# A change to a kernel

A Trainium2 kernel in raw Bass. Each change is traced through the code before it is run; then its result is given, and at the end why.

## The inputs

From the reference program:

~~~python
D_MODEL = 1024
BATCH = 1
SEQ = 256
DEPTH = 1
PLE_DIM = 256
CHUNK = 128
A_GROUPS = 8
A_GROUP_DIM = D_MODEL // A_GROUPS
A_WIDTH = A_GROUPS * A_GROUP_DIM
B_HEADS = 8
B_QK_DIM = 64
B_V_DIM = 2 * B_QK_DIM
B_QK_WIDTH = B_HEADS * 2 * B_QK_DIM
B_WIDTH = B_HEADS * B_V_DIM
Q_BLOCK = 128
ROPE_THETA = 10000.0
LN_EPS = 1e-5
RMS_EPS = 1e-5
DEEPNORM_ALPHA = (2 * DEPTH) ** 0.25
DEEPNORM_BETA = (8 * DEPTH) ** -0.25
IN_SIZES = (A_WIDTH, A_WIDTH, A_WIDTH, B_QK_WIDTH, B_QK_WIDTH, B_WIDTH, B_WIDTH, D_MODEL, D_MODEL)
IN_WIDTH = sum(IN_SIZES)
IN_OFFSETS = tuple(int(o) for o in np.cumsum(IN_SIZES)[:-1])
B_V_OFFSET = 3 * A_WIDTH + 2 * B_QK_WIDTH
MLA_HEADS = 8
MLA_Q_LORA = 256
MLA_KV_LORA = 128
MLA_NOPE = 64
MLA_ROPE = 32
MLA_V = 64
MLA_QK = MLA_NOPE + MLA_ROPE
MLA_WIDTH = MLA_HEADS * MLA_V
FOX_HEADS = 8
FOX_HEAD_DIM = 64
FOX_WIDTH = FOX_HEADS * FOX_HEAD_DIM
IN_COLS = MLA_Q_LORA + MLA_KV_LORA + MLA_ROPE + 3 * FOX_WIDTH + FOX_HEADS + 2 * D_MODEL
def setup_inputs(seed=0):
    out = dict(first_inputs(seed))
    for name, value in second_inputs(seed + 1).items():
        if name != "x":
            out[name + "_2"] = value
    return out
def setup_inputs(seed=0):
    import zlib
    import numpy as np
    out = dict(_drawn_inputs(seed))
    spreads = {}
    factors = {'a_ln_g': 5.131,
     'a_ln_b': 5.83,
     'a_b_s': 2.785,
     'b_lam_k1': 8.0,
     'b_lam_q2': 8.0,
     'b_subln_g': 6.486,
     'g_mix_norm_2': 3.579,
     'g_q_lat_2': 8.0,
     'g_kv_lat_2': 6.692,
     'g_final_2': 7.84,
     'g_ffn_norm_2': 2.908}
    for name, (base, spread) in spreads.items():
        noise = np.random.default_rng([zlib.crc32(name.encode()), seed]).standard_normal(out[name].shape)
        drawn = base * np.exp(spread * noise) if base else spread * noise
        out[name] = __import__('jax').numpy.asarray(drawn.astype(out[name].dtype))
    for name, factor in factors.items():
        out[name] = (out[name] * factor).astype(out[name].dtype)
    return out
~~~

## The kernel

This version passes the check below. Parts that the changes do not touch are left out, as marked.

~~~python
from contextlib import ExitStack
import concourse.bass as bass
from concourse import mybir
F32 = mybir.dt.float32
I32 = mybir.dt.int32
F32R = mybir.dt.float32r
ALU = mybir.AluOpType
ACT = mybir.ActivationFunctionType
AX = mybir.AxisListType
NS = 5
NH = 6
NE = 15
NP = 32
# ... lines 14 to 22 left out
    def wait_ge(self, sem, v):
        if self.met.get(sem.name, 0) < v:
            self.met[sem.name] = v
            self.e.wait_ge(sem, v)
class Events:
    def __init__(self, sem, names=()):
        self.sem, self.n, self.at = sem, 0, {}
# ... lines 30 to 33 left out
        self.at[name] = self.n
# ... lines 35 to 51 left out
def two_blocks(nc, D, out):
    ctx = ExitStack()
    with ctx:
        def sem(name):
            return ctx.enter_context(nc.semaphore(name))
        base = -(-nc.sbuf_base // 32) * 32
        ctx.enter_context(nc.sbuf_tensor("slab", [128, (nc.sbuf_usable_end - base) // 4 - 16], F32))
        pos = [0]
        def place(name, shape, dt=F32, at=None):
            n = 4
            for q in shape[1:]:
                n *= q
            off = pos[0] if at is None else at
            if at is None:
                pos[0] += -(-n // 32) * 32
            return nc.alloc_sbuf_tensor_at(name, shape, dt, offset=base + off)
        ident = place("ident", [128, 128])
        stri = place("stri", [128, 128])
        ones = place("ones", [128, 128])
# ... lines 71 to 73 left out
        st = place("st", [128, 256])
        modcol = place("modcol", [128, 4, 8])
        rt = place("rt", [128, 2, 512])
        gs = place("gs", [128, 2, 16])
        gsb = place("gsb", [128, 2, 16])
# ... lines 79 to 84 stand in the diff
        X0 = pos[0]
        ring = place("ring", [128, NS, 2048])
        mring = place("mring", [128, 2, 1024])
        hl = place("hl", [128, NH, 1024], F32R)
        rlo = place("rlo", [128, NS, 2048], F32R, at=X0)
        L0, L1 = (place(f"L{i}", [128, 2, 8, 256], F32R) for i in range(2))
        X1 = pos[0]
# ... lines 92 to 103 left out
        pos_att = pos[0]
        att = place("att", [128, 2, 768])
        assert base + pos[0] <= nc.sbuf_usable_end
        pL = place("pL", [128, 2, 2, 256], F32R, at=pos_att)
        K = 1024
        ring2 = place("ring2", [128, 3, 2048], at=X0)
        assert X0 + 13 * 8192 <= X1
        ht3 = place("ht3", [128, 8, 256], at=X1)
        h3hl = place("h3hl", [128, 2, 2, 1024], F32R, at=X1 + 8 * K)
        xe = place("xe", [128, 8, 512], at=X1 + 24 * K)
        yy = place("yy", [128, 2, 1024], F32R, at=X1 + 40 * K)
        sh_ = place("sh_", [128, 2, 768], at=X1 + 40 * K)
        hh = place("hh", [128, 3, 256], at=X1 + 48 * K)
        ppt = place("ppt", [128, 4, 256], F32R, at=X1 + 51 * K)
        rgt = place("rgt", [128, 2, 256], F32R, at=X1 + 55 * K)
        two = place("two", [128, 2, 128], F32R, at=X1 + 57 * K)
        rkz = place("rkz", [128, 2, 2, 64], at=X1 + 58 * K)
        gtt = place("gtt", [128, 2, 2, 64], at=X1 + 59 * K)
        pp = place("pp", [128, 2, 512], F32R, at=gbuf_at)
        slots_all = place("slots_all", [128, (X1 + 60 * K + (NE - 13) * 8192) // 4], at=0)
        place_at = [X0 // 4 + 2048 * j for j in range(13)] + \
                   [(X1 + 60 * K) // 4 + 2048 * j for j in range(NE - 13)]
        assert base + X1 + 60 * K + (NE - 13) * 8192 <= nc.sbuf_usable_end
        gfin = place("gfin", [128, 1024], at=X1 + 8 * K)
# ... lines 128 to 134 stand in the diff
        def feat(buf):
            return buf.rearrange("p m n -> p (m n)").rearrange("p (k t) -> p k t", k=8)
        def heads(buf, m, d):
            return buf[:, m, :].rearrange("p (h d) -> p h d", d=d)
        def half(c):
            return slice(512 * c, 512 * c + 512)
        def tok(m):
            return slice(128 * m, 128 * m + 128)
        def spread(ap, n):
            return ap.unsqueeze(len(ap.shape)).to_broadcast(list(ap.shape) + [n])
# ... lines 145 to 150 left out
        UA, VA, ZB, GA, GB, ZG, PL, R, XN = B(2), B(6), B(0), B(3), B(6), gbuf, B(5), B(0), B(1)
# ... lines 152 to 160 left out
        GATES, SLOT = gbuf, cols[:, 67:68]
# ... lines 162 to 260 left out
        place2 = [5] + [(len(loads) + q) % NS for q in range(NS)] + [11, 12, 6, 7, 8, 9, *range(13, NE), 10]
        loads2, at2 = [], {}
        def load2(name, k, src):
            at2[name] = len(loads2)
# ... lines 265 to 272 left out
        for E in range(0, 64, 2):
# ... lines 274 to 276 left out
            if E == 0:
                load2("sd", 2, kn(D["w_sh_down_2"], 0, 1024))
            else:
                downs(E - 2)
        downs(62)
        slot2_sem = [sem(f"slotb{j}") for j in range(NE)]
# ... lines 283 to 288 stand in the diff
        def both_slots(e_, k):
            a, b = (place_at[place2[at2[(w, e_)] % NE]] for w in "gu")
            v = slots_all[:, a + 256 * k:a + 256 * k + 256]
            return bass.AP(v.tensor, v.offset, [list(v.ap[0]), [b - a, 2], [1, 256]])
        consts_in, x_in, gb_in, gfin_in = (sem(n) for n in ("consts_in", "x_in", "gb_in", "gfin_in"))
# ... lines 294 to 306 left out
        lat_v, lat_a, lat_set, roped2, fz_v, fz_a, lf_set, fx_set = (sem(n) for n in (
            "lat_v", "lat_a", "lat_set", "roped2", "fz_v", "fz_a", "lf_set", "fx_set"))
        r2_set, sq2_a, rt2_v, rt2_a, xp_set = (sem(n) for n in ("r2_set", "sq2_a", "rt2_v", "rt2_a", "xp_set"))
        shared_in, sc_set = sem("shared_in"), sem("sc_set")
# ... lines 311 to 316 stand in the diff
        ev_a, ev_v = Events(sem("ev_a")), Events(sem("ev_v"))
        for lead in steps_of:
            for name, m in ((name, m) for m in range(2) for name in names_of[lead]):
                dve = name.rstrip("01") in BY_DVE or (name in SHARED and m == 0)
# ... lines 321 to 324 left out
        pe_aux, aux_a, aux_v, aux_p = (Events(sem(n)) for n in ("pe_aux", "aux_a", "aux_v", "aux_p"))
        aux_names, bank_no, last_in, was_in = [], {}, {}, {}
        def aux(name, by, at=None):
            pe_aux.add(name)
            {"v": aux_v, "a": aux_a, "p": aux_p}[by].add(name)
# ... lines 330 to 333 left out
        def read(name):
            ev = next(q for q in (aux_v, aux_a, aux_p) if name in q.at)
            return ev.sem, ev.at[name]
# ... lines 337 to 442 left out
        def bank(name):
            return PS[bank_no[name]]
        def was_in_bank(name):
            return was_in[name]
        th = Events(sem("th"))
# ... lines 448 to 455 left out
        def pair_of(name, m, j0, q):
            L, k0 = PAIR_TO[name]
            return L[:, q, k0 + j0:k0 + j0 + 4, tok(m)]
        def stats_at(n):
            return 16 + 16 * (n % 3)
        consts = (
            (posi[:, :], D["pos"]), (invf[:, :], row("k_invf", 48)), (cols[:, :], D["cols"]), (brd[:, :], row("small", 456)),
            (ident[:, :], D["k_mats"][:, 0]), (mneg[:, :], D["k_mats"][:, 3]), (tri[:, :], D["k_mats"][:, 1]),
            (stri[:, :], D["k_mats"][:, 2]), (iota[:, :], D["k_iota"]),
        )
        loads2_of = list(at2)
# ... lines 467 to 473 left out
        for t, halves in (step for v in steps_of.values() for step in v):
# ... lines 475 to 478 left out
            assert all(g < at_piece for g, m in halves), t
            ready_with.append(range(first, at_piece))
        wg_, wu_, wd_ = (ring2[:, q, :] for q in range(3))
        wgk_, wuk_ = (v.rearrange("p (k n) -> p k n", k=8) for v in (wg_, wu_))
# ... lines 483 to 488 stand in the diff
            return f
        def ov_sync(e):
            with e.Fori(0, 64) as i:
                e.wait_ge(ov_pe, i * 4 + 1)
                e.dma_start(wg_.rearrange("p (k n) -> p k n", k=8), D["w_exp_gate_2"][bass.ds(i, 1)]
                            .rearrange("e (p k) n -> p (e k) n", k=8)).then_inc(ov_w, 16)
                e.dma_start(wu_.rearrange("p (k n) -> p k n", k=8), D["w_exp_up_2"][bass.ds(i, 1)]
                            .rearrange("e (p k) n -> p (e k) n", k=8)).then_inc(ov_w, 16)
                e.dma_start(wdk_, D["w_exp_down_2"][bass.ds(i, 1)]
                            .rearrange("e (k p) n -> p (e k) n", p=128)).then_inc(ov_w, 16)
            e.wait_ge(ov_pe, 4 * 64 + 1)
        def ov_tensor(e):
            e.sem_inc(ov_pe, 1)
            with e.Fori(0, 64) as i:
                e.wait_ge(ov_w, i * 48 + 48)
                for m in range(2):
                    for w, o in ((wgk_, 0), (wuk_, 256)):
                        for k in range(8):
# ... lines 507 to 513 stand in the diff
                                        sh_[:, m, 256 + 128 * j:384 + 128 * j], ident[:, :])
                x.then_inc(ov_pe, 1)
                e.wait_ge(ov_act, i * 3 + 3)
                for m in range(2):
                    for c in range(2):
                        for j in range(2):
                            x = e.matmul(PS[4 + 2 * m + c][:, :],
                                         sh_[:, m, 512 + 128 * j:640 + 128 * j],
                                         wdk_[:, j, 512 * c:512 * c + 512], start=False, stop=j == 1,
                                         skip_group_check=True)
                x.then_inc(ov_pe, 1)
        def ov_scalar(e):
            with e.Fori(0, 64) as i:
                for m in range(2):
                    e.wait_ge(ov_pe, i * 4 + 2 + m)
                    e.activation(sh_[:, m, 0:256], PS[m][:, 0:256], ACT.Silu).then_inc(ov_act, 1)
# ... lines 530 to 535 stand in the diff
                    e.wait_ge(ov_act, i * 3 + 1 + m)
# ... lines 537 to 542 stand in the diff
        def _(e):
            w = Waits(e)
            def freed(i):
                kind = loads[i][0]
                if kind == "weights":
# ... lines 548 to 579 left out
            for i, (k, src) in enumerate(loads2):
                j = place2[i % NE]
                if i >= NE:
# ... lines 583 to 585 left out
                    elif name == "sd":
                        w.wait_ge(sh_pe, 1)
# ... lines 588 to 599 left out
                else:
                    w.wait_ge(pe_w, 2 * npieces)
                    if j > 12:
                        w.wait_ge(*evacuated("wp1", 1))
                        w.wait_ge(sq2_a, 4)
                        w.wait_ge(*read(("mod", 11)))
                dst = slot2(loads2_of[i])[:, 0:k * src.shape[2]].rearrange("p (a b) -> p a b", a=k)
                if loads2_of[i] == "shared":
                    dst = slot2("shared").rearrange("p (a b) -> p a b", a=8)
                    e.dma_start(dst[:, :, 0:64], WR).then_inc(shared_in, 16)
                    dst = dst[:, :, 64:256]
                e.dma_start(dst, src).then_inc(slot2_sem[i % NE], 16)
            for j in range(NE):
                w.wait_ge(slot2_sem[j], 16 * ((len(loads2) - 1 - j) // NE + 1))
# ... lines 614 to 623 stand in the diff
            w = Waits(e)
            for n, (dst, src) in enumerate(consts):
                if n == 4:
                    w.wait_ge(xt_in[1], 16)
                e.dma_start(dst, src).then_inc(consts_in, 16)
            def mod_part(q, k):
                c, acc = in_turn[q // 4], macc[:, in_turn[q // 4] % 2, :]
                v, s, n = mring[:, q % 2, half(k % 2)], cond[:, k:k + 1], 15 * (q // 4) + 2 * k
                w.wait_ge(mod_in[q % 2], 16 * (q // 2 + 1))
                if k == 0:
                    w.wait_ge(cond_a, 1)
                    if c in before_mod:
                        w.wait_ge(pe_aux.sem, pe_aux.at[("mod", before_mod[c])])
# ... lines 637 to 641 left out
            def wsT_below():
# ... lines 643 to 645 left out
                e.affine_select(out=v, in_=v, compare_op=ALU.is_ge, fill=0.0, base=0, pattern=[[0, 8], [1, 128]],
# ... lines 647 to 674 left out
            w.wait_ge(*read(("mod", 11)))
# ... lines 676 to 683 left out
            w.wait_ge(pe_aux.sem, pe_aux.at[("g", NP // 4 - 1, 7)])
            e.dma_start(gfin[:, :], row("g_final_2", 1024)).then_inc(gfin_in, 16)
        @block.tensor
        def _(e):
            w = Waits(e)
            def mm(o, l, r, start, stop):
                return e.matmul(o, l, r, start=start, stop=stop)
# ... lines 691 to 693 left out
            def take(name):
                if was_in_bank(name):
                    w.wait_ge(*read(was_in_bank(name)))
# ... lines 697 to 699 left out
            def wait_read(*names):
                for name in names:
                    w.wait_ge(*read(name))
            def wait_turned(name, groups=(0, 4)):
                for j0 in groups:
                    for m in range(2):
                        w.wait_ge(*read((name, m, j0)))
# ... lines 707 to 836 left out
            def l_ready(name):
                return lambda m, kk: w.wait_ge(*read((name, m, 4 * (kk // 4))))
# ... lines 839 to 874 left out
            def h_turn(m):
                spread_tokens("hT", m, lambda m, j: R[:, m, 128 * j:128 * j + 128], DIAG, lambda m, j0: w.wait_ge(xn_set, m + 1))
# ... lines 877 to 939 left out
            def route(b, m, ks):
                w.wait_ge(*here2("shared"))
# ... lines 942 to 950 left out
            def h3_back(m):
                turn_tokens("h3", m, lambda m, j: ht3[:, j, tok(m)], lambda m, j0: wait_read(("h3T", m, j0)))
# ... lines 953 to 1000 left out
            def turn_p(i):
# ... lines 1002 to 1004 left out
                taken(mm(b[:, :], two[:, i % 2, :], rgt[:, :, :].rearrange("p a t -> p (a t)"), True, True))
            def gate_up(i):
                b = take(("gu", i))
                s = 128 * (i % 4)
                if i == NP - 1:
                    for n, o in (("g", 0), ("u", 256)):
                        for k in range(8):
                            wait_read(("g", i // 4, k))
                            for q in range(2):
                                w.wait_ge(*here2((n, 2 * i + q)))
                                x = mm(b[64 * q:64 * q + 64, o:o + 256], xe[:, k, s + 64 * q:s + 64 * q + 64],
                                       slot2((n, 2 * i + q))[:, 256 * k:256 * k + 256], k == 0, k == 7)
                else:
                    for k in range(8):
                        wait_read(("g", i // 4, k))
                        for q in range(2):
                            w.wait_ge(*here2(("g", 2 * i + q)))
                            w.wait_ge(*here2(("u", 2 * i + q)))
                            x = mm(b[64 * q:64 * q + 64, :].rearrange("p (w n) -> p w n", w=2),
# ... lines 1024 to 1038 stand in the diff
                            x = mm(PS[4 + 2 * m + c][:, :], sh_[:, m, 512 + 128 * j:640 + 128 * j], wsd[:, j, half(c)],
                                   j == 0, False)
                x.then_inc(sh_pe, 1)
            def turn_h(i):
                b = take(("h", i))
# ... lines 1044 to 1047 left out
            def down(i):
                wait_read(("h", i))
                for c in range(2):
                    b = take(("d", i, c))
                    for j in range(2):
                        for q in range(2):
                            w.wait_ge(*here2(("d", 2 * i + q)))
                            x = mm(b[64 * q:64 * q + 64, :], hh[:, 2, 128 * j + 64 * q:128 * j + 64 * q + 64],
                                   slot2(("d", 2 * i + q))[:, 1024 * j + 512 * c:1024 * j + 512 * c + 512], j == 0, j == 1)
                    taken(x)
            def combine_both(i):
                for m in range(2):
                    combine(i, m, i == NP - 1)
# ... lines 1061 to 1068 left out
            for j in range(1, NP):
                turn_h(j - 1)
                gate_up(j)
                down(j - 1)
                if j + 1 < NP:
                    turn_p(j + 1)
                if j >= 2:
# ... lines 1076 to 1088 stand in the diff
            w = Waits(e)
            side = Side()
            def act(o, i, f, **kw):
                return e.activation(o, i, f, **kw)
            def done(name, m):
                w.wait_ge(pe_w, pe_at[(blocks[name][-1], m)])
            def aux_done(name):
                w.wait_ge(pe_aux.sem, pe_aux.at[name])
            def keep(name, dst, f, pre=None):
                for m in range(2):
                    if (name, m) in ev_a.at:
# ... lines 1100 to 1102 left out
                        act(dst(m), PS[bank_of[name] + m][:, 0:pieces[blocks[name][0]][2]], f).then_inc(ev_a.sem, 1)
# ... lines 1104 to 1122 left out
            def layer_norm():
                w.wait_ge(vln_v, 1)
                act(st[:, 68:70], st[:, 68:70], ACT.Sqrt).then_inc(vln_a, 1)
                for _ in range(4):
                    yield
            def head_norm():
                w.wait_ge(*read(("o", 7)))
                oo, sq_ = OO.rearrange("p m n -> p (m n)"), KT.rearrange("p m n -> p (m n)")
                for m in range(2):
                    c = slice(1024 * m, 1024 * m + 1024)
                    act(sq_[:, c], oo[:, c], ACT.Square).then_inc(hn_a, 1)
                    yield
                w.wait_ge(hn_v, 1)
                act(st[:, 80:96], st[:, 80:96], ACT.Sqrt).then_inc(hn_a, 1)
                for _ in range(7):
                    yield
            def probs(name, n, u, st0, scale, before):
# ... lines 1140 to 1144 left out
                for qt in range(2):
                    W = 128 * (qt + 1)
                    x = act(E[:, 128 * qt:128 * qt + W], b[:, 128 * qt:128 * qt + W], ACT.Exp,
                            bias=st[:, st0 + 4 + 2 * qt + u:st0 + 5 + 2 * qt + u], scale=scale,
                            accum_out=st[:, st0 + 2 * qt + u:st0 + 2 * qt + u + 1])
                x.then_inc(aux_a.sem, 1)
            def weights_of_head(s):
                if 1 <= s < 9:
# ... lines 1153 to 1156 left out
                    act(att[:, h % 2, 0:384], bank(("t", h))[:, 0:384], ACT.Copy).then_inc(aux_a.sem, 1)
# ... lines 1158 to 1161 left out
            def weights_of_pair(n0, s):
                n = n0 + s
                if 1 <= s < 5:
# ... lines 1165 to 1167 left out
                    act(att[:, (n - 1) % 2, 384:768], bank(("t2", n - 1, 1))[:, 0:384], ACT.Copy).then_inc(aux_a.sem, 1)
# ... lines 1169 to 1176 left out
            def project(name, dst=None, f=ACT.Copy, pre=None, at={}):
                four = len(blocks[name]) == 4
                for n, (t, _) in enumerate(steps_of[name]):
                    for g in ready_with[t]:
                        i, view, *_ = pieces[g]
                        if g < 4:
                            w.wait_ge(xt_in[g], 16)
                            act(L0[:, 0, 2 * g:2 * g + 2, :], XTF[:, 2 * g:2 * g + 2, :], ACT.Copy).then_inc(x_hi, 1)
# ... lines 1185 to 1187 left out
                        act(hi_of(g), view, ACT.Copy).then_inc(hi, 1)
# ... lines 1189 to 1207 left out
            def turned(name, dst, width=128, pre=None, groups=(0, 4)):
                for j0 in groups:
# ... lines 1210 to 1212 left out
                    act(dst[0:width, j0:j0 + 4, tok(1)],
                        bank((name, 1, j0))[0:width, :].rearrange("p (j t) -> p j t", j=4), ACT.Copy).then_inc(aux_a.sem, 1)
            def rounded(name, groups=(0, 4), tokens=(0, 1)):
                for j0 in groups:
                    for m in tokens:
                        aux_done((name, m, j0))
                        act(pair_of(name, m, j0, 0), bank((name, m, j0))[:, :].rearrange("p (j t) -> p j t", j=4),
                            ACT.Copy).then_inc(th.sem, 1)
# ... lines 1221 to 1255 left out
            act(pL[:, 0], slot(i)[:, 0:512].rearrange("p (k t) -> p k t", k=2), ACT.Copy).then_inc(p_hi, 1)
# ... lines 1257 to 1263 left out
            def ln_square(m):
                w.wait_ge(ln_v, 2 * m + 1)
                act(UA[:, m, :], R[:, m, :], ACT.Square, bias=st[:, 74 + m:75 + m],
                    accum_out=st[:, 168 + m:169 + m]).then_inc(ln_a, 1)
                w.wait_ge(ln_v, 2 * m + 2)
                act(st[:, 76 + m:77 + m], st[:, 76 + m:77 + m], ACT.Sqrt).then_inc(ln_a, 1)
            def square(m, c):
                w.wait_ge(x2_set, 2 * m + c + 1)
                act(GA[:, m, half(c)], R[:, m, half(c)], ACT.Square,
                    accum_out=st[:, 64 + 2 * m + c:65 + 2 * m + c]).then_inc(sq_a, 1)
            def square_root(m):
                w.wait_ge(rt_v, m + 1)
                act(st[:, 68 + m:69 + m], st[:, 68 + m:69 + m], ACT.Sqrt).then_inc(rt_a, 1)
            def h_round(m, j0):
                tmp = rt[:, j0 // 4, :].rearrange("p (j t) -> p j t", j=4)
                if m == 1:
# ... lines 1280 to 1282 left out
                    for j in range(4):
                        x = act(tmp[:, j, :], bank(("hT", m, j0))[:, 128 * j:128 * j + 128], ACT.Identity,
                                scale=Am[:, j0 + j:j0 + j + 1], bias=modcol[:, 0, j0 + j:j0 + j + 1])
                    x.then_inc(aux_a.sem, 1)
                w.wait_ge(*read(("hT", m, j0)))
                act(pair_of("hT", m, j0, 0), tmp, ACT.Copy).then_inc(th.sem, 1)
# ... lines 1289 to 1306 left out
            for base_ in (64, 136):
                w.wait_ge(lat_v, 1 + (base_ == 136))
                act(st[:, base_ + 4:base_ + 6], st[:, base_ + 4:base_ + 6], ACT.Sqrt).then_inc(lat_a, 1)
            def fox(name, buf):
                project(name)
                done(name, 1)
                act(heads(buf, 1, 66)[:, :, 0:64], PS[bank_of[name] + 1][:, :].rearrange("p (h d) -> p h d", d=64),
                    ACT.Copy).then_inc(ev_a.sem, 1)
# ... lines 1315 to 1317 left out
            act(FT, FT, ACT.Exp, scale=-1.0).then_inc(own_a, 1)
# ... lines 1319 to 1322 left out
            def middle():
                for c in range(2):
                    aux_done(("qu", c, 1))
                    act(QU[:, 1, 384 * c:384 * c + 384], bank(("qu", c, 1))[:, 0:384], ACT.Copy).then_inc(aux_a.sem, 1)
                for c in range(2):
# ... lines 1328 to 1330 left out
                    act(heads(V2, 1, 64)[:, 4 * c:4 * c + 4, :], s[:, :, 64:128], ACT.Copy).then_inc(aux_a.sem, 1)
# ... lines 1332 to 1345 left out
            def square2(m, c):
                w.wait_ge(r2_set, 2 * m + c + 1)
                act(B(2)[:, m, half(c)], R[:, m, half(c)], ACT.Square,
                    accum_out=st[:, 64 + 2 * m + c:65 + 2 * m + c]).then_inc(sq2_a, 1)
            def square_root2(m):
                w.wait_ge(rt2_v, m + 1)
                act(st[:, 68 + m:69 + m], st[:, 68 + m:69 + m], ACT.Sqrt).then_inc(rt2_a, 1)
            def h3_shift(m):
                aux_done(("h3T", m, 4))
                for j in range(4, 8):
                    x = act(ht3[:, j, tok(m)], bank(("h3T", m, 4))[:, 128 * (j - 4):128 * (j - 4) + 128], ACT.Identity,
                            scale=Af[:, j:j + 1], bias=modcol[:, 2, j:j + 1])
                x.then_inc(aux_a.sem, 1)
# ... lines 1359 to 1362 left out
            def h3_high(m):
                for j0 in (0, 4):
                    aux_done(("h3", m, j0))
                    act(h3hl[:, 0, m, 128 * j0:128 * j0 + 512], bank(("h3", m, j0))[:, :], ACT.Copy).then_inc(th.sem, 1)
# ... lines 1367 to 1379 left out
            act(sh_[:, :, 0:192], br[:, :, 64:256], ACT.Silu).then_inc(aux_a.sem, 1)
# ... lines 1381 to 1383 left out
            def turned_shared():
                aux_done("rT")
                act(rgt[:, 0, :], bank("rT")[:, 0:256], ACT.Copy).then_inc(aux_a.sem, 1)
                aux_done("gT")
                act(rgt[:, 1, :], bank("gT")[:, 0:256], ACT.Copy).then_inc(th_g, 1)
                for m in range(2):
                    aux_done(("sT", m))
                    act(sh_[:, m, 512:768], bank(("sT", m))[:, 0:256], ACT.Copy).then_inc(aux_a.sem, 1)
            def gathered(g):
                if g:
                    aux_done(("gu", 4 * g - 1))
                for k in range(0, 8, 2):
                    aux_done(("g", g, k))
                    act(xe[:, k, :], bank(("g", g, k))[:, :], ACT.Copy).then_inc(aux_a.sem, 1)
# ... lines 1398 to 1403 left out
            for j in range(1, NP + 1):
                aux_done(("h", j - 1))
                if j >= 2:
                    aux_done(("d", j - 2, 1))
# ... lines 1408 to 1434 stand in the diff
        @block.vector
        def _(e):
            w = Waits(e)
            side = Side()
            own = [0]
            def tt(o, a, b, op):
                return e.tensor_tensor(o, a, b, op)
            def tsc(o, a, s1, s2, op0, op1):
                return e.tensor_scalar(o, a, s1, s2, op0, op1) if op1 is not None else e.tensor_scalar(o, a, s1, None, op0)
            def stt(o, a, s, b, op0, op1):
                return e.scalar_tensor_tensor(out=o, in0=a, scalar=s, in1=b, op0=op0, op1=op1)
            def mine(x):
                own[0] += 1
                x.then_inc(own_v, 1)
            def wait_mine():
                w.wait_ge(own_v, own[0])
            def done(name, m):
                w.wait_ge(pe_w, pe_at[(blocks[name][-1], m)])
            def aux_done(name):
                w.wait_ge(pe_aux.sem, pe_aux.at[name])
            def tables(base_, pcol, fcol, nf, q):
# ... lines 1456 to 1491 left out
                tsc(r, r, 3.1415925, -3.1415925, ALU.min, ALU.max).then_inc(ang_v, 1)
# ... lines 1493 to 1498 left out
            def set_up():
# ... lines 1500 to 1512 left out
                tsc(nlam, st[:, 6:7], -LAM_INIT, None, ALU.add, None).then_inc(lam_v, 1)
# ... lines 1514 to 1572 left out
            def mod_sum(c):
# ... lines 1574 to 1586 left out
                x.then_inc(aux_v.sem, 1)
# ... lines 1588 to 1600 left out
            def maxes_of_head(s):
                if s >= 2:
                    h = s - 2
                    aux_done(("o", h))
                    e.tensor_copy(OO[:, :, 128 * h:128 * h + 128],
                                  bank(("o", h))[:, 0:256].rearrange("p (m d) -> p m d", m=2)).then_inc(aux_v.sem, 1)
                if s < 8:
                    maxes([("s", s, u) for u in range(2)], stats_at(s), 1.0)
            def probs_of_head(s):
                if s < 8:
                    st0 = stats_at(s)
                    w.wait_ge(*read(("s", s, 1)))
# ... lines 1613 to 1625 left out
            def pair(n0, s, scale):
                n = n0 + s
                if 1 <= s < 5:
# ... lines 1629 to 1631 left out
                    e.tensor_copy(att[:, (n - 1) % 2, 0:384], bank(("t2", n - 1, 0))[:, 0:384]).then_inc(aux_v.sem, 1)
                if s >= 2:
                    p = s - 2
                    st0 = stats_at(n - 2)
                    w.wait_ge(*read(("s2", n - 2, 1)))
# ... lines 1637 to 1644 left out
                    x.then_inc(aux_v.sem, 1)
# ... lines 1646 to 1650 left out
            def project(name, evac=None, at={}):
# ... lines 1652 to 1655 left out
                for n, (t, _) in enumerate(steps_of[name]):
                    for g in ready_with[t]:
                        if g < 4:
                            s = slice(2 * g, 2 * g + 2)
                            w.wait_ge(x_hi, g + 1)
                            tt(L0[:, 1, s, :], XTF[:, s, :], L0[:, 0, s, :].bitcast(F32), ALU.subtract).then_inc(x_lo, 1)
                        w.wait_ge(hi, g + 1)
                        tt(pieces[g][3], pieces[g][1], hi_of(g).bitcast(F32), ALU.subtract).then_inc(lo, 1)
# ... lines 1664 to 1678 left out
            def layer_norm(lg, lb):
# ... lines 1680 to 1693 left out
                for m in range(2):
                    stt(VA[:, m, :], VA[:, m, :], st[:, 70 + m:71 + m], lb, ALU.mult, ALU.add).then_inc(va_n, 1)
                    yield
            def head_norm():
# ... lines 1698 to 1708 left out
                tsc(ssq, ssq, 1.0 / 128, 1e-5, ALU.mult, ALU.add).then_inc(hn_v, 1)
# ... lines 1710 to 1726 left out
            def completed(name, groups=(0, 4), tokens=(0, 1)):
                for j0 in groups:
                    for m in tokens:
                        w.wait_ge(th.sem, th.at[(name, m, j0)])
                        tt(pair_of(name, m, j0, 1), bank((name, m, j0))[:, :].rearrange("p (j t) -> p j t", j=4),
                           pair_of(name, m, j0, 0).bitcast(F32), ALU.subtract).then_inc(aux_v.sem, 1)
            def turned(name, dst, width=128, pre=None):
                for j0 in (0, 4):
# ... lines 1735 to 1737 left out
                    e.tensor_copy(dst[0:width, j0:j0 + 4, tok(0)],
                                  bank((name, 0, j0))[0:width, :].rearrange("p (j t) -> p j t", j=4)).then_inc(aux_v.sem, 1)
            e.memset(ones[:, :], 1.0).then_inc(ones_set, 1)
# ... lines 1741 to 1769 left out
            for m in range(2):
                for c in range(2):
# ... lines 1772 to 1778 left out
                    x.then_inc(aux_v.sem, 1)
                w.wait_ge(*read(("sa", m, 1)))
# ... lines 1781 to 1828 left out
            def wo(c, m):
# ... lines 1830 to 1832 left out
                e.scalar_tensor_tensor(out=o, in0=PS[bank_of[f"wo{c}"] + m][:, :], scalar=1.0, in1=o, op0=ALU.mult,
                                       op1=ALU.add, accum_out=st[:, 160 + 2 * m + c:161 + 2 * m + c]).then_inc(ev_v.sem, 1)
            il = once["ln"]
            lg, lb = slot(il)[:, 0:1024], slot(il)[:, 1024:2048]
            def less_mean(m):
# ... lines 1838 to 1840 left out
                tsc(st[:, 74 + m:75 + m], st[:, 72 + m:73 + m], -1.0 / 1024, None, ALU.mult, None).then_inc(ln_v, 1)
# ... lines 1842 to 1844 left out
            def variance(m):
                w.wait_ge(ln_a, 2 * m + 1)
                tsc(st[:, 76 + m:77 + m], st[:, 168 + m:169 + m], 1.0 / 1024, 1e-5, ALU.mult, ALU.add).then_inc(ln_v, 1)
            def scale(m):
# ... lines 1849 to 1851 left out
            def scaled(m, c):
                stt(R[:, m, half(c)], XN[:, m, half(c)], st[:, 78 + m:79 + m], lb[:, half(c)], ALU.mult, ALU.add)                    .then_inc(x2_set, 1)
            def root(m, v_sem, a_sem, post):
                v = st[:, 68 + m:69 + m]
                mine(tt(v, st[:, 64 + 2 * m:65 + 2 * m], st[:, 65 + 2 * m:66 + 2 * m], ALU.add))
                wait_mine()
                tsc(v, v, 1.0 / 1024, 1e-6, ALU.mult, ALU.add).then_inc(v_sem, 1)
                w.wait_ge(a_sem, m + 1)
                post(e.reciprocal(st[:, 70 + m:71 + m], v))
            def mean_square(m, v_sem):
                v = st[:, 68 + m:69 + m]
                mine(tt(v, st[:, 64 + 2 * m:65 + 2 * m], st[:, 65 + 2 * m:66 + 2 * m], ALU.add))
                wait_mine()
                tsc(v, v, 1.0 / 1024, 1e-6, ALU.mult, ALU.add).then_inc(v_sem, 1)
            def diagonal(m):
# ... lines 1867 to 1869 left out
                tsc(DIAG(m), ident[:, :], st[:, 70 + m:71 + m], None, ALU.mult, None).then_inc(xn_set, 1)
            def h_rows(q):
                return rt[:, q, :].rearrange("p (j t) -> p j t", j=4)
            def h_shift(j0):
# ... lines 1874 to 1878 left out
                x.then_inc(aux_v.sem, 1)
            def h_low(m, j0):
                w.wait_ge(th.sem, th.at[("hT", m, j0)])
                tt(pair_of("hT", m, j0, 1), h_rows(j0 // 4), pair_of("hT", m, j0, 0).bitcast(F32), ALU.subtract)                    .then_inc(h_lo, 1)
# ... lines 1883 to 1929 left out
            for base_ in (64, 136):
# ... lines 1931 to 1936 left out
                tsc(v, v, 1e-6, None, ALU.add, None).then_inc(lat_v, 1)
# ... lines 1938 to 1952 left out
            def rope_lat():
                w.wait_ge(*read(("qu", 1, 1)))
                w.wait_ge(*read(("qu", 1, 0)))
# ... lines 1956 to 1973 left out
            tt(FZ, FZ, FT, ALU.subtract).then_inc(lf_set, 1)
            project("fk", fox_evac("fk", FK))
            for m in range(2):
# ... lines 1977 to 1980 left out
                x.then_inc(aux_v.sem, 1)
            aux_done("F")
            tsc(FL, bank("F")[:, 0:16], 8.0, None, ALU.mult, None).then_inc(aux_v.sem, 1)
            for buf, name, acc, one, sg in ((FQ, "fq", 64, 65, 1.0), (FK, "fk", 65, 64, -1.0)):
                for m in range(2):
# ... lines 1986 to 1988 left out
                    w.wait_ge(*read("F"))
# ... lines 1990 to 1995 left out
            def middle():
                for c in range(2):
                    aux_done(("qu", c, 0))
                    e.tensor_copy(QU[:, 0, 384 * c:384 * c + 384], bank(("qu", c, 0))[:, 0:384]).then_inc(aux_v.sem, 1)
                for c in range(2):
# ... lines 2001 to 2003 left out
                    e.tensor_copy(heads(V2, 0, 64)[:, 4 * c:4 * c + 4, :], s[:, :, 64:128]).then_inc(aux_v.sem, 1)
# ... lines 2005 to 2016 left out
            w.wait_ge(*read(("mod", 9)))
# ... lines 2018 to 2027 left out
            def wp(c, m):
                o, s = R[:, m, half(c)], B(2)[:, m, half(c)]
                done(f"wp{c}", m)
                tt(s, PS[bank_of[f"wp{c}"] + m][:, :], GATES[:, 0, half(c)], ALU.mult).then_inc(ev_v.sem, 1)
                w.wait_ge(*evacuated(f"wp{c}", m))
                tt(o, o, s, ALU.add).then_inc(r2_set, 1)
            def scaled_rows(m):
# ... lines 2035 to 2037 left out
                tsc(xp[:, m, :], R[:, m, :], st[:, 70 + m:71 + m], None, ALU.mult, None).then_inc(xp_set, 1)
            def h3_low(m):
                for j0 in (0, 4):
                    w.wait_ge(th.sem, th.at[("h3", m, j0)])
                    c = slice(128 * j0, 128 * j0 + 512)
                    tt(h3hl[:, 1, m, c], bank(("h3", m, j0))[:, :], h3hl[:, 0, m, c].bitcast(F32), ALU.subtract)\
                        .then_inc(aux_v.sem, 1)
            def h3_shift(m):
# ... lines 2046 to 2049 left out
                x.then_inc(aux_v.sem, 1)
# ... lines 2051 to 2125 left out
            def shared_act(m):
                w.wait_ge(silu_a, m + 1)
                tt(sh_[:, m, 0:256], sh_[:, m, 0:256], bank(("sh", m))[:, 64:320], ALU.mult).then_inc(aux_v.sem, 1)
# ... lines 2129 to 2132 left out
            tsc(RK, RK, 1.0, None, ALU.subtract, None).then_inc(rk_set, 1)
# ... lines 2134 to 2144 left out
            tsc(GT, GT, 2.5, None, ALU.mult, None).then_inc(gt_set, 1)
            w.wait_ge(gt_set, 1)
            e.tensor_copy(gtt[:, :, :, :], GT.unsqueeze(2).to_broadcast([128, 2, 2, 64])).then_inc(gt_set, 1)
            shared_act(0)
            mine(stt(GTV, RK, float(CAP), GT, ALU.is_ge, ALU.mult))
            e.tensor_reduce(st[:, 52:53], b[:, 128:192], AX.X, ALU.max).then_inc(aux_v.sem, 1)
            w.wait_ge(*read("rank"))
            e.tensor_copy(cnt[:, :], st[:, 52:53]).then_inc(cnt_set, 1)
# ... lines 2153 to 2159 left out
            def gathered(g):
                if g:
                    aux_done(("gu", 4 * g - 1))
                for k in range(1, 8, 2):
                    aux_done(("g", g, k))
                    e.tensor_copy(xe[:, k, :], bank(("g", g, k))[:, :]).then_inc(aux_v.sem, 1)
            def turned_p(i):
                aux_done(("p", i))
                b = bank(("p", i))
                if i >= 4:
                    w.wait_ge(comb, 2 * i - 6)
                mine(tsc(ppt[:, i % 4, :], b[:, 0:256], SLOT, None, ALU.is_equal, None))
                wait_mine()
                e.scalar_tensor_tensor(out=rt[:, 1, 128:384], in0=b[:, 256:512], scalar=1.0, in1=ppt[:, i % 4, :].bitcast(F32),
                                       op0=ALU.mult, op1=ALU.mult, accum_out=gslot[:, i % 3:i % 3 + 1])\
                    .then_inc(aux_p.sem, 1)
            def gated(i):
                w.wait_ge(silu_a, 2 + i + 1)
                w.wait_ge(*read(("p", i)))
                if i:
                    aux_done(("h", i - 1))
                stt(hh[:, 1, :], bank(("gu", i))[:, 256:512], gslot[:, i % 3:i % 3 + 1], hh[:, 0, :], ALU.mult,
                    ALU.mult).then_inc(aux_v.sem, 1)
            gathered(0)
            w.wait_ge(th_g, 1)
            tt(rgt[64:128, 1, :], bank("gT")[64:128, 0:256], rgt[64:128, 1, :].bitcast(F32), ALU.subtract)\
# ... lines 2186 to 2223 stand in the diff
    from concourse import mybir as mb
    from concourse.bass_utils import run_bass_kernel_spmd as run
    I = {k: np.asarray(v) for k, v in inputs.items()}
    f = np.float32
# ... lines 2228 to 2274 left out
~~~

## The check

Each version is built for the chip and then run in the instruction-level simulator with its race detector on. The run must end, and the outputs must be finite and agree with the reference within bounds. A version can fail by a data race, a semaphore race, a deadlock, NaN or inf, wrong values, a read of memory that it has not written, or a refusal by the build. The simulator fills memory that was never written with NaN and refuses most reads of bytes that still belong to an earlier tile.

## Change 1, to the kernel above

~~~diff
--- before.py
+++ after.py
@@ -79,6 +79,7 @@
         g8 = place("g8", [128, 16, 8])
         gslot = place("gslot", [128, 8])
         cnt = place("cnt", [128, 1], I32)
+        rbuf_at = pos[0]
         rbuf = place("rbuf", [128, 2, 1024])
         gbuf_at = pos[0]
         gbuf = place("gbuf", [128, 2, 1024])
@@ -128,7 +129,12 @@
         xp = place("xp", [128, 2, 1024], at=X1 + 16 * K)
         shb = place("shb", [128, 8, 320], at=X1 + 24 * K)
         fb = place("fb", [128, 2, 1024], at=X1 + 24 * K)
-        junk = place("junk", [128, 2, 1024], at=X1 + 16 * K)
+        ident2 = place("ident2", [128, 128], F32R, at=X1 + 12 * K)
+        junk = place("junk", [128, 2, 1024], at=X1 + 32 * K)
+        rhi = place("rhi", [128, 2, 1024], F32R, at=X1 + 16 * K)
+        rlo2 = place("rlo2", [128, 2, 1024], F32R, at=rbuf_at)
+        gy = [place("gy0", [128, 512], at=X1 + 58 * K), place("gy1", [128, 512], at=X1 + 60 * K + (NE - 13) * 8192)]
+        assert base + X1 + 62 * K + (NE - 13) * 8192 <= nc.sbuf_usable_end
         PS = [ctx.enter_context(nc.psum_tensor(f"ps{i}", [128, 512], F32)) for i in range(8)]
         def B(i):
             return rbuf[:, :, :] if i == 0 else bs[:, i - 1, :].rearrange("p (m n) -> p m n", m=2)
@@ -283,6 +289,9 @@
         def slot2(name):
             a = place_at[place2[at2[name] % NE]]
             return slots_all[:, a:a + 2048]
+        yy2 = place("yy2", [128, 2, 1024], F32R, at=4 * place_at[place2[at2[("g", 2 * NP - 4)] % NE]])
+        def y_of(i):
+            return yy2 if i == NP - 2 else yy
         def here2(name):
             i = at2[name]
             return slot2_sem[i % NE], 16 * (i // NE + 1)
@@ -311,6 +320,7 @@
         sel_set, gt_set, rk_set, cnt_set, silu_a, sh_v, pick, gate_set, sh_pe, comb, th_g, two_set = (sem(n) for n in (
             "sel_set", "gt_set", "rk_set", "cnt_set", "silu_a", "sh_v", "pick", "gate_set", "sh_pe", "comb", "th_g", "two_set"))
         fin_v, fin_a, root_v, root_a, res_v = (sem(n) for n in ("fin_v", "fin_a", "root_v", "root_a", "res_v"))
+        sd_set, y_lo, r_hi, r_lo, inv_v, res_a = (sem(n) for n in ("sd_set", "y_lo", "r_hi", "r_lo", "inv_v", "res_a"))
         ov_w, ov_pe, ov_act, ov_dve = (sem(n) for n in ("ov_w", "ov_pe", "ov_act", "ov_dve"))
         BY_DVE = ("ple", "ba", "bb", "wo", "om", "of", "wp")
         SHARED = ("c0", "fq", "fk", "fv")
@@ -483,6 +493,7 @@
         wdk_ = wd_.rearrange("p (k n) -> p k n", k=2)
         def over(body):
             def f(e):
+                e.wait_ge(cnt_set, 1)
                 many = e.value_load(cnt[0:1, 0:1], min_val=0, max_val=256)
                 with e.If(many > CAP):
                     body(e)
@@ -507,7 +518,7 @@
                             x = e.matmul(PS[m][:, o:o + 256], ht3[:, k, 128 * m:128 * m + 128], w[:, k],
                                          start=k == 0, stop=k == 7)
                     x.then_inc(ov_pe, 1)
-                e.wait_ge(ov_dve, i * 2 + 2)
+                e.wait_ge(ov_dve, i * 3 + 3)
                 for m in range(2):
                     for j in range(2):
                         x = e.transpose(PS[2][:, 256 * m + 128 * j:256 * m + 128 * j + 128],
@@ -530,6 +541,8 @@
                 e.wait_ge(ov_pe, i * 4 + 4)
                 e.activation(sh_[:, :, 512:768], PS[2][:, :].rearrange("p (m n) -> p m n", m=2), ACT.Copy)\
                  .then_inc(ov_act, 1)
+            e.wait_ge(ov_pe, 4 * 64 + 1)
+            e.activation(st[:, 255:256], ones[:, 0:1], ACT.Sqrt)
         def ov_vector(e):
             with e.Fori(0, 64) as i:
                 for m in range(2):
@@ -537,6 +550,9 @@
                     e.scalar_tensor_tensor(out=sh_[:, m, 256:512], in0=PS[m][:, 256:512],
                                            scalar=GTV[:, m, bass.ds(i, 1)], in1=sh_[:, m, 0:256],
                                            op0=ALU.mult, op1=ALU.mult).then_inc(ov_dve, 1)
+                e.wait_ge(ov_w, i * 48 + 48)
+                e.tensor_tensor(wdk_, wdk_, GATES[:, 1, :].unsqueeze(1).to_broadcast([128, 2, 1024]), ALU.mult)\
+                 .then_inc(ov_dve, 1)
             e.wait_ge(ov_pe, 4 * 64 + 1)
         block = ctx.enter_context(nc.Block())
         @block.sync
@@ -614,10 +630,9 @@
             w.wait_ge(comb, 2 * NP)
             w.wait_ge(aux_v.sem, aux_v.n)
             w.wait_ge(aux_a.sem, aux_a.n)
-            w.wait_ge(cnt_set, 1)
             over(ov_sync)(e)
             for m in range(2):
-                w.wait_ge(res_v, 2 * m + 1)
+                w.wait_ge(res_v, m + 1)
                 e.dma_start(out[tok(m), half(0)], fb[:, m, half(0)]).then_inc(outs[0], 16)
         @block.gpsimd
         def _(e):
@@ -1024,15 +1039,16 @@
                                    xe[:, k, s + 64 * q:s + 64 * q + 64], both_slots(2 * i + q, k), k == 0, k == 7)
                 taken(x)
             def combine(i, m, last):
-                wait_read(("p", i), ("d", i, 0), ("d", i, 1))
+                wait_read(("p", i))
                 for c in range(2):
+                    w.wait_ge(y_lo, 2 * i + c + 1)
                     for q in range(2):
-                        x = mm(PS[4 + 2 * m + c][:, :], ppt[:, i % 4, tok(m)], yy[:, q, half(c)], False, last and q == 1)
+                        x = mm(PS[4 + 2 * m + c][:, :], ppt[:, i % 4, tok(m)], y_of(i)[:, q, half(c)], False, last and q == 1)
                 x.then_inc(comb, 1)
             def shared_down():
                 wait_turned("h3")
                 wait_read("router", ("sT", 0), ("sT", 1), *(("g", 0, k) for k in range(4, 8)), *aux_names[aux_dense - 4:aux_dense], *(("mod", c) for c in MOD_SUM["end"]))
-                w.wait_ge(*here2("sd"))
+                w.wait_ge(sd_set, 1)
                 for c in range(2):
                     for m in range(2):
                         for j in range(2):
@@ -1076,13 +1092,20 @@
                     combine_both(j - 2)
                 if j % 4 == 3 and j + 1 < NP:
                     gather(j // 4 + 1)
+            def residual():
+                w.wait_ge(r_hi, 3)
+                w.wait_ge(r_lo, 2)
+                for m in range(2):
+                    for c in range(2):
+                        for r in (rhi, rlo2):
+                            mm(PS[4 + 2 * m + c][:, :], ident2[:, :], r[:, m, half(c)], False, False)
             turn_h(NP - 1)
+            down(NP - 1)
             combine_both(NP - 2)
-            down(NP - 1)
+            residual()
             combine_both(NP - 1)
             w.wait_ge(aux_v.sem, aux_v.n)
             w.wait_ge(aux_a.sem, aux_a.n)
-            w.wait_ge(cnt_set, 1)
             over(ov_tensor)(e)
         @block.scalar
         def _(e):
@@ -1408,27 +1431,39 @@
                 act(hh[:, 2, :], bank(("h", j - 1))[:, 0:256], ACT.Copy).then_inc(aux_a.sem, 1)
                 if j < NP:
                     silu(j)
+                if j == NP - 1:
+                    act(st[:, 255:256], ones[:, 0:1], ACT.Sqrt)
                 for c in range(2):
-                    aux_done(("d", j - 1, c))
-                    w.wait_ge(*((comb, 2 * j - 2) if j >= 2 else (sh_pe, 1)))
-                    act(yy[:, 0, half(c)], bank(("d", j - 1, c))[:, :], ACT.Copy).then_inc(th.sem, 1)
+                    w.wait_ge(*read(("d", j - 1, c)))
+                    if j - 1 != NP - 2:
+                        w.wait_ge(*((comb, 2 * min(j - 1, NP - 2)) if j >= 2 else (sh_pe, 1)))
+                    act(y_of(j - 1)[:, 0, half(c)], gy[c][:, :], ACT.Copy).then_inc(th.sem, 1)
                 if j % 4 == 3 and j + 1 < NP:
                     gathered(j // 4 + 1)
-            w.wait_ge(comb, 2 * NP)
-            w.wait_ge(aux_v.sem, aux_v.n)
-            w.wait_ge(cnt_set, 1)
+                if j == NP - 3:
+                    aux_done(("g", NP // 4 - 1, 7))
+                    act(ident2[:, :], ident[:, :], ACT.Copy).then_inc(r_hi, 1)
+                    for m in range(2):
+                        act(rhi[:, m, :], rbuf[:, m, :], ACT.Copy).then_inc(r_hi, 1)
             over(ov_scalar)(e)
-            act(st[:, 255:256], ones[:, 0:1], ACT.Sqrt)
-            for m in range(2):
-                for c in range(2):
-                    w.wait_ge(fin_v, 2 * m + c + 1)
-                    act(junk[:, m, half(c)], fb[:, m, half(c)], ACT.Square,
-                        accum_out=st[:, 64 + 2 * m + c:65 + 2 * m + c]).then_inc(fin_a, 1)
-            for m in range(2):
+            def square_out(m, c):
+                w.wait_ge(comb, 2 * NP - 1 + m)
+                act(junk[:, m, half(c)], PS[4 + 2 * m + c][:, :], ACT.Square,
+                    accum_out=st[:, 64 + 2 * m + c:65 + 2 * m + c]).then_inc(fin_a, 1)
+            def root_out(m):
                 w.wait_ge(root_v, m + 1)
                 act(st[:, 68 + m:69 + m], st[:, 68 + m:69 + m], ACT.Sqrt).then_inc(root_a, 1)
+            square_out(0, 0)
+            square_out(0, 1)
+            square_out(1, 0)
+            root_out(0)
+            square_out(1, 1)
+            root_out(1)
             for m in range(2):
-                w.wait_ge(res_v, 2 * m + 2)
+                w.wait_ge(inv_v, m + 1)
+                w.wait_ge(fin_v, 2 * m + 2)
+                act(fb[:, m, half(1)], fb[:, m, half(1)], ACT.Copy, scale=st[:, 70 + m:71 + m]).then_inc(res_a, 1)
+                w.wait_ge(res_a, m + 1)
                 e.dma_start(out[tok(m), half(1)], fb[:, m, half(1)]).then_inc(outs[1], 16)
             for q in range(2):
                 w.wait_ge(outs[q], 32)
@@ -2186,38 +2221,54 @@
                 .then_inc(aux_v.sem, 1)
             turned_p(0)
             turned_p(1)
+            w.wait_ge(*here2("sd"))
+            w.wait_ge(*read(("mod", 11)))
+            tt(slot2("sd").rearrange("p (k n) -> p k n", k=2), slot2("sd").rearrange("p (k n) -> p k n", k=2),
+               GATES[:, 1, :].unsqueeze(1).to_broadcast([128, 2, 1024]), ALU.mult).then_inc(sd_set, 1)
             gated(0)
             for j in range(1, NP + 1):
                 if j < NP:
                     gated(j)
+                for c in range(2):
+                    aux_done(("d", j - 1, c))
+                    if j >= 2:
+                        w.wait_ge(y_lo, 2 * j - 3 + c)
+                    tt(gy[c][:, :], bank(("d", j - 1, c))[:, :], GATES[:, 1, half(c)], ALU.mult).then_inc(aux_v.sem, 1)
                 if j + 1 < NP:
                     turned_p(j + 1)
                 for c in range(2):
                     w.wait_ge(th.sem, th.at[("d", j - 1, c)])
-                    tt(yy[:, 1, half(c)], bank(("d", j - 1, c))[:, :], yy[:, 0, half(c)].bitcast(F32), ALU.subtract)\
-                        .then_inc(aux_v.sem, 1)
+                    tt(y_of(j - 1)[:, 1, half(c)], gy[c][:, :], y_of(j - 1)[:, 0, half(c)].bitcast(F32), ALU.subtract)\
+                        .then_inc(y_lo, 1)
+                if j == NP - 3:
+                    for m in range(2):
+                        w.wait_ge(r_hi, m + 2)
+                        tt(rlo2[:, m, :], rbuf[:, m, :], rhi[:, m, :].bitcast(F32), ALU.subtract).then_inc(r_lo, 1)
                 if j % 4 == 3 and j + 1 < NP:
                     gathered(j // 4 + 1)
                 if j % 4 == 1 and j + 3 < NP:
                     selectors(j // 4 + 1)
-            w.wait_ge(comb, 2 * NP)
-            w.wait_ge(aux_a.sem, aux_a.n)
-            w.wait_ge(cnt_set, 1)
             over(ov_vector)(e)
-            for m in range(2):
-                for c in range(2):
-                    o = fb[:, m, half(c)]
-                    mine(tt(o, PS[4 + 2 * m + c][:, :], GATES[:, 1, half(c)], ALU.mult))
-                    wait_mine()
-                    tt(o, o, R[:, m, half(c)], ALU.add).then_inc(fin_v, 1)
-            for m in range(2):
-                w.wait_ge(fin_a, 2 * m + 2)
-                root(m, root_v, root_a, mine)
-                wait_mine()
+            def times_final(m):
+                w.wait_ge(comb, 2 * NP - 1 + m)
                 w.wait_ge(gfin_in, 16)
                 for c in range(2):
-                    stt(fb[:, m, half(c)], fb[:, m, half(c)], st[:, 70 + m:71 + m], gfin[:, half(c)], ALU.mult, ALU.mult)\
-                        .then_inc(res_v, 1)
+                    tt(fb[:, m, half(c)], PS[4 + 2 * m + c][:, :], gfin[:, half(c)], ALU.mult).then_inc(fin_v, 1)
+            def mean(m):
+                w.wait_ge(fin_a, 2 * m + 2)
+                mean_square(m, root_v)
+            def scaled_out(m):
+                w.wait_ge(root_a, m + 1)
+                e.reciprocal(st[:, 70 + m:71 + m], st[:, 68 + m:69 + m]).then_inc(inv_v, 1)
+                w.wait_ge(inv_v, m + 1)
+                w.wait_ge(fin_v, 2 * m + 1)
+                tsc(fb[:, m, half(0)], fb[:, m, half(0)], st[:, 70 + m:71 + m], None, ALU.mult, None).then_inc(res_v, 1)
+            times_final(0)
+            mean(0)
+            times_final(1)
+            scaled_out(0)
+            mean(1)
+            scaled_out(1)
 def kernel(**inputs):
     import numpy as np
     import concourse.bacc as bacc
~~~

### Trace

1. Hunks in order:
- `rbuf_at` records the offset of `rbuf`.
- New placements: `ident2` (X1+12K), `junk` moved to X1+32K, `rhi` (X1+16K), `rlo2` over `rbuf`, `gy0` (X1+58K), `gy1` (X1+76K), and an assert 2 KiB higher.
- `yy2` over the slot of `("g", 60)`, with `y_of`.
- Semaphores `sd_set, y_lo, r_hi, r_lo, inv_v, res_a`.
- `over` gains the `cnt_set` wait. `ov_dve` goes from 2 to 3 per trip, the overflow down weights are gated, and a Sqrt is added.
- Sync waits `res_v, m + 1`.
- PE: `combine` waits `y_lo`, `shared_down` waits `sd_set`, `residual` adds into banks 4-7, and `down(NP - 1)` moves up.
- ACT: copies from `gy`, makes `ident2` and `rhi`, squares from PSUM, scales half 1.
- DVE: gates `sd`, fills `gy`, makes `rlo2`, has a new tail.

2. Placement. `gfin` ends at X1+12K, where the 512-byte `ident2` starts. `rhi` fills 16K..24K. `fb` fills 24K..32K and `junk` 32K..40K, together the 16 KiB of `xe`. `h3hl` covers 8K..24K, so `ident2` and `rhi` overwrite it. Can a gather still be reading it? `gather(7)` is issued at j=27, and ACT at j=29 runs `aux_done(("g", NP // 4 - 1, 7))` first. That closes it. `fb` and `junk` are written after `comb` 63, behind every `gate_up` on PE, whose matmuls complete in order.

3. `gy0` covers `rkz` and `gtt`. Its first write follows `aux_done(("d", 0, 0))`, after rank and gate have been turned; the DVE itself waited `th_g` earlier. Whether `selectors` rereads `rkz` is in left-out lines. `gy1` needs 2048 more bytes, X1+76K to X1+78K; the total cannot be formed, because some of the placements before X1 are left out.

4. `yy2` is 2*1024*4 = 8192 bytes, one slot, and `place_at` counts words, so the factor 4 is right. Is the slot reloaded? Experts 60 to 63 give eight gate/up loads, and the printed order has `downs(58)`, `downs(60)`, `downs(62)` behind the respective pairs. If `g60` leads its pair, 13 loads follow it, fewer than 15, so none lands in its slot. The ACT write at j=31 waits `read(("d", 30, c))`, behind `gate_up(30)`. It is free.

5. `gy` counts. At j the DVE waits `y_lo >= 2*j - 3 + c`. For j=2 that is 1 and 2, reached by trip 1; for j=32 it is 61 and 62, reached by trip 31. ACT's read of `gy` is covered because the DVE waited `th.at[("d", j - 1, c)]` before each subtract. The ACT copy waits `read(("d", j-1, c))`, which is the `aux_v` increment on the write of `gy`. The order of `aux_v` increments is unchanged: `gated(j)`, then d0, d1, with `turned_p` using `aux_p`.

6. Cycle test over j. `combine(i)` waits `y_lo >= 2*i + c + 1`, met in DVE trip i+1. PE runs `combine(j-2)` in trip j, so it needs DVE trip j-1. In DVE trip j, `turned_p(j+1)` needs `comb >= 2*j - 4`, which is `combine(j-3)` from PE trip j-1. ACT in trip j needs `comb >= 2*j - 2`, reached by `combine(j-2)` after `turn_p(j+1)`. At j=31 `i == NP - 2` uses `yy2` without a wait. At j=32 the wait is `comb >= 60`, so `combine(29)` has finished with `yy`. PE runs `turn_h(31)`, `down(31)`, `combine(30)`: `down(31)` needs only the h copy, the loads of its down weights and freed banks. No cycle.

7. Can `sd_set` block? The DVE gives it after `turned_p(0)` and `turned_p(1)`. If PE issued `shared_down` before `turn_p(1)`, both would wait for ever. PE lines 1061 to 1068 are left out, so the order is not visible. The multiply waits the DMA (`here2("sd")`) and `read(("mod", 11))`, and the slot's reload waits `sh_pe, 1`. Data order is sound.

8. Algebra. Before: PSUM times `GATES[:, 1]`, plus `R`. Now the shared down weights and each routed y are gated by output column, and `ident2` times (`rhi` + `rlo2`) adds R. Banks 4-7 were started by `shared_down` with `j == 0`; the residual uses start False, so it accumulates. `rlo2` is computed in place over `rbuf`, element for element. `r_hi` counts 1 for `ident2`, then 2 and 3; the DVE waits 2, 3 and PE waits 3, with `r_lo` 2. ACT and DVE write the F32R operands, as they do for `yy`. Equal up to rounding.

9. Overflow path. The DVE gives three `ov_dve` increments per trip, matching `i * 3 + 3`. It multiplies `wdk_` after all 48 of `ov_w`, and the next load waits `ov_pe` 4*i+1. The removed `comb` waits on ACT and DVE are covered by `ov_pe` behind PE's own order. `cnt_set` precedes `value_load` on each engine.

10. Tail. ACT squares banks 4 and 5 once `comb >= 63`, and the DVE multiplies the same banks once `comb >= 63`. Does anything order these two reads? No line does. They read the same bytes and write `junk` and `fb`, so no value depends on the order. The Trainium skill's page "PSUM — Partial Sum Buffer" says that ScalarE and VectorE reading one bank and quadrant at once collide on silicon, reads against reads included. Bank 4 is exposed, and 6 likewise after `comb` 64. On the chip this is a fault; whether the simulator's detector counts two reads as a conflict is not settled by any printed line. The step stays open.

11. Remaining tail. `mean(0)` waits `fin_a` 2; ACT's third square stands before `root_out(0)`, and it waits only `comb`. `scaled_out` waits `root_a`, then its own `inv_v`, then `fin_v` 2m+1. ACT waits `inv_v` and `fin_v` 2m+2, then scales half 1 while the DVE scales half 0: disjoint columns. Sync stores after `res_v` m+1 and ACT after `res_a` m+1. The counts match. The Copy has a `[128,1]` scale operand, which the Trainium skill's ScalarE page allows for an ACTIVATE.

12. Weighing. Buffers, counts and algebra close. The riskiest new access is the pair of unordered reads of banks 4 to 7 by `square_out` and `times_final`; no write competes, because `comb` 2*NP-1+m closes the PE side. Next are the unseen place of `shared_down` and the 2 KiB at the end. The forecast is a pass, with a bank conflict as the main alternative.

Verdict before the run: it passes the check (chance of passing: 64 in 100).

### Result

The version failed with a data race.

~~~text
PsumBankConflict: PSUM bank conflict (core 0): DVE READ(ps4) and the earlier Activation READ(ps4) both use PSUM bank 4, partitions 0-31, and nothing orders them: the earlier instruction is Activation instruction #561 and engine DVE is only synchronized with Activation instructions through #560.
Prior Instruction I-7416 : ACT Activation wait:S[comb]>=63 out=[dt.float32@junk_104_set:[[2048, 128], [1, 512]], dt.float32@st_55_set+64:[[256, 128], [1, 1]]] in=[dt.float32@ps4_set:[[512, 128], [1, 512]], 0, 1, 0] func=ActivationFunctionType.Square  update:S[fin_a]++1
Current Instruction I-9475 : DVE TensorTensor wait:S[gfin_in]>=16 out=[dt.float32@fb_102_set:[[2048, 128], [1, 512]]] in=[dt.float32@ps4_set:[[512, 128], [1, 512]], dt.float32@gfin_99_set:[[1024, 128], [1, 512]]] op=AluOpType.mult  update:S[fin_v]++1
~~~

## Trying a fix

Step 10 found it: Activation I-7416 is `square_out(0, 0)` and DVE I-9475 the first multiply of `times_final(0)`. Both read `ps4` behind `comb` 63 only. Banks 5 to 7 share the slip. The DVE needs `fin_a` at `2 * m + c + 1` before each read.

~~~diff
--- before.py
+++ after.py
@@ -2254,4 +2254,5 @@
                 w.wait_ge(gfin_in, 16)
                 for c in range(2):
+                    w.wait_ge(fin_a, 2 * m + c + 1)
                     tt(fb[:, m, half(c)], PS[4 + 2 * m + c][:, :], gfin[:, half(c)], ALU.mult).then_inc(fin_v, 1)
             def mean(m):
~~~

ACT squares banks 4, 5, 6, 7 in that order, so each count names the square of the bank about to be read. The new risk is a cycle: count 4 stands behind `root_out(0)`, which needs `root_v` 1 from `mean(0)`; the DVE issues that before `times_final(1)`, so none forms. What remains is a later fault in the tail that this message hid, such as an output or scale race; the printed counts there close. Chance of passing: 88 in 100.

The patched version passed the check.

The run confirms that the four `fin_a` waits satisfy the detector and that the tail ends with right values; the patched version was not run on a chip. It cures the fault, banks 5 to 7 included. It gives up the freedom of the DVE to start on a bank before ACT's square. The try's "behind `comb` 63 only" is not exact: the DVE read also waits `gfin_in` 16, which orders nothing against ACT.

## Why change 1 failed

The rule is that ScalarE and VectorE may not read one PSUM bank and quadrant at once. The check enforces it, and the Trainium skill's PSUM page has such reads raise `PSUM_COLLISION` and mostly return wrong data, to be expected on a chip whenever the two overlap. Before change 1 only the DVE read banks 4 to 7 in the tail; ACT squared `fb` in SBUF after `fin_v, 2 * m + c + 1`.

The trace in hindsight. Step 10 found the pair and then left it open, reasoning that "no value depends on the order". That holds for which read comes first, but not when the two overlap, by the PSUM page it cited. It was right that no printed line settled whether the simulator's detector counts two reads; the message shows that it does. With the page counting reads against reads and the check running a race detector, the open step should have weighed towards a failure.

Step 12 then played the risk down with "no write competes", which does not answer a bank conflict between two reads, and kept the conflict only as the main alternative to its wrong forecast of a pass. The removed ACT wait `fin_v, 2 * m + c + 1`, together with the move of the square from `fb` to PSUM, showed before the run that the ordering was gone.

The slot, `gy`, `comb` and `y_lo` counts of steps 4 to 6 recount correctly. The trace named no second fault, and the patched version showed none.

To carry over. When a change makes one engine access a PSUM bank and quadrant that another engine also accesses, look for a wait, direct or through a chain of waits, that orders the two accesses in one direction or the other. Two reads need it too, even though no value seems to depend on their order.
